# A change to a kernel

A Trainium2 kernel in Tile. Each change is traced through the code before it is run; then its result is given, and at the end why.

## The inputs

From the reference program:

~~~python
D_MODEL = 1024
BATCH = 1
SEQ = 1024
DEPTH = 2
D_BRANCH = D_MODEL
S5_GROUP = 16
S5_GROUPS = D_BRANCH // S5_GROUP
S5_STATE = 64
S5_DT_MIN = 1e-3
S5_DT_MAX = 1e-1
POOL_WINDOWS = (2, 4, 8, 16)
POOL_GROUP = D_BRANCH // len(POOL_WINDOWS)
CONV_EXPAND = 2
D_CONV = CONV_EXPAND * D_MODEL
CONV_WIDTH = 3
N_EVEN = (DEPTH + 1) // 2
N_ODD = DEPTH // 2
RMS_EPS = 1e-6
kernel_name = "hybrid_s5_pool_shortconv_trunk"
~~~

The reference program's inputs, by name, type and shape:

~~~text
x: float32 [1, 1024, 1024]
norm_g: float32 [2, 1024]
final_g: float32 [1024]
ev_w_in: float32 [1, 1024, 4096]
ev_w_out: float32 [1, 2048, 1024]
s5_a_re: float32 [1, 64, 64]
s5_a_im: float32 [1, 64, 64]
s5_log_dt: float32 [1, 64]
s5_b_re: float32 [1, 64, 64, 16]
s5_b_im: float32 [1, 64, 64, 16]
s5_c_re: float32 [1, 64, 16, 64]
s5_c_im: float32 [1, 64, 16, 64]
s5_d: float32 [1, 1024]
s5_w_glu: float32 [1, 1024, 2048]
s5_b_glu: float32 [1, 2048]
pool_w: float32 [1, 4, 256, 256]
pool_scale: float32 [1, 1024]
sc_w_in: float32 [1, 1024, 8192]
sc_conv_w: float32 [1, 3, 2048]
sc_conv_b: float32 [1, 2048]
sc_w_out: float32 [1, 2048, 1024]
~~~

## The kernel

This version passes the check below.

~~~python
import math
from contextlib import ExitStack
import concourse.bass as bass
import concourse.tile as tile
from concourse import mybir
from concourse._compat import with_exitstack
F32 = mybir.dt.float32
F32R = mybir.dt.float32r
I32 = mybir.dt.int32
AF = mybir.ActivationFunctionType
ALU = mybir.AluOpType
P = 128
T = 1024
D = 1024
NK = D // P
NG = 64
NH = 16
NJ = 8
NC = 128
EPS = 1e-6
MAGIC = 12582912.0
HOOK = None
@with_exitstack
def trunk(ctx: ExitStack, tc: tile.TileContext, a: dict, out: bass.AP):
    nc = tc.nc
    ctx.enter_context(tc.manual_schedule())
    cp = ctx.enter_context(tc.tile_pool(name="cp", bufs=1))
    ap_ = ctx.enter_context(tc.tile_pool(name="actp", bufs=1))
    wp = ctx.enter_context(tc.tile_pool(name="wp", bufs=2))
    sp = ctx.enter_context(tc.tile_pool(name="sp", bufs=1))
    dp = ctx.enter_context(tc.tile_pool(name="dp", bufs=1, space=bass.MemoryType.DRAM))
    ps_acc = ctx.enter_context(tc.tile_pool(name="ps_acc", bufs=3, space=bass.MemoryType.PSUM))
    ps_aux = ctx.enter_context(tc.tile_pool(name="ps_aux", bufs=2, space=bass.MemoryType.PSUM))
    V, A, G, PE, S = nc.vector, nc.scalar, nc.gpsimd, nc.tensor, nc.sync
    LD = nc.scalar
    ctr = [0]
    def slot(tag, shape, dtype=F32):
        ctr[0] += 1
        return sp.tile(shape, dtype, tag=tag, name=f"{tag}_{ctr[0]}")
    def blk(t):
        return t.rearrange("p (j c) -> p j c", j=NJ)
    vec = cp.tile([P, 112], F32, name="vec")
    S.dma_start(vec, a["vec"])
    g1, g2, gf, psc, bval, bgate = (vec[:, i * 8 : i * 8 + 8] for i in range(6))
    cw = [vec[:, 48 + 16 * i : 64 + 16 * i] for i in range(3)]
    cb = vec[:, 96:112]
    def acc_tile():
        ctr[0] += 1
        return ps_acc.tile([P, T], F32, tag="acc", name=f"acc_{ctr[0]}")
    def aux_tile():
        ctr[0] += 1
        return ps_aux.tile([P, 512], F32, tag="aux", name=f"aux_{ctr[0]}")
    act = {}
    def act_slot(k, shape):
        ctr[0] += 1
        return ap_.tile(shape, F32R, tag=f"a{k}", name=f"a{k}_{ctr[0]}")
    def act_tiles(k, shape=(T,)):
        t = act_slot(k, [P, 2, *shape])
        act[k] = (t[:, 0], t[:, 1])
        return act[k]
    def split_to(h, l, src, scale=None, e=None):
        if scale is None:
            A.activation(h, src, AF.Copy)
            (e or V).tensor_tensor(out=l, in0=src, in1=h, op=ALU.subtract)
        else:
            A.activation(h, src, AF.Copy, scale=scale)
            V.scalar_tensor_tensor(out=l, in0=src, scalar=scale, in1=h, op0=ALU.mult, op1=ALU.subtract)
    units = []
    class Unit:
        def __init__(self, src, mm, evac=None, cols=T, fetch=None):
            self.src, self.mm, self.evac, self.cols, self.fetch = src, mm, evac, cols, fetch
    def load(u):
        ctr[0] += 1
        u.raw = wp.tile([P, T], F32, tag="raw", name=f"raw_{ctr[0]}")
        LD.dma_start(u.raw[:, : u.cols], u.src)
    def wsplit(u):
        ctr[0] += 1
        u.hi = wp.tile([P, T], F32R, tag="whi", name=f"whi_{ctr[0]}")
        u.lo = wp.tile([P, T], F32R, tag="wlo", name=f"wlo_{ctr[0]}")
        c = u.cols
        split_to(u.hi[:, :c], u.lo[:, :c], u.raw[:, :c])
    def mm_k(u, acc, k, first, last, parts, wk=None):
        h, l = parts
        wk = k if wk is None else wk
        w1 = u.hi[:, wk * P : wk * P + P]
        w2 = u.lo[:, wk * P : wk * P + P]
        for i, (w, x) in enumerate(((w1, h), (w1, l), (w2, h))):
            for n in range(2):
                PE.matmul(acc[:, n * 512 : n * 512 + 512], lhsT=w, rhs=x[:, n * 512 : n * 512 + 512],
                          start=first and i == 0, stop=last and i == 2)
    def spread(work, n):
        done = 0
        for i in range(n):
            upto = (i + 1) * len(work) // n
            yield work[done:upto]
            done = upto
    def mm_full(u, work):
        u.acc = acc_tile()
        places = spread(work, NK - 1)
        for k in range(NK):
            if k:
                for f in next(places):
                    f()
            mm_k(u, u.acc, k, k == 0, k == NK - 1, act[k])
    pre, mids, post = {}, {}, {}
    def at(d, s, f):
        d.setdefault(s, []).append(f)
    def rms_work(sums_of, dst, n):
        nb = n // P
        def small():
            sums = sums_of()
            ps = aux_tile()
            for j in range(nb):
                for i, q in enumerate(sums):
                    PE.matmul(ps[:, j : j + 1], lhsT=q[:, j * P : j * P + P], rhs=ones[:, 0:1],
                              start=i == 0, stop=i == len(sums) - 1)
            av, y, t = (rsm[:, i, :nb] for i in range(3))
            ts(V, av, ps[:, :nb], 1.0 / D, ALU.mult, EPS, ALU.add)
            A.activation(y, av, AF.Sqrt)
            V.reciprocal(y, y)
            tt(V, t, av, y, ALU.mult)
            tt(V, t, t, y, ALU.mult)
            ts(V, t, t, -0.5, ALU.mult, 1.5, ALU.add)
            tt(V, y, y, t, ALU.mult)
            dg = dst().rearrange("p (a b) -> p a b", b=P)
            tt(V, dg, ident.unsqueeze(1).to_broadcast([P, nb, P]), y.unsqueeze(2).to_broadcast([P, nb, P]), ALU.mult)
        def rows():
            dg = dst()
            for i in range(0, n, 512):
                w = min(512, n - i)
                ps = aux_tile()
                PE.matmul(ps[:, :w], lhsT=ones, rhs=dg[:, i : i + w], start=True, stop=True)
                A.activation(dg[:, i : i + w], ps[:, :w], AF.Copy)
        return [small, rows]
    rs = {}
    ud = [dp.tile([P, NJ, NC], F32, name=f"ud{k}") for k in range(NK)]
    yd = [dp.tile([P, NJ, NC], F32, name=f"yd{k}") for k in range(NK)]
    sgad = [dp.tile([P, T], F32, name=f"sgad{k}") for k in range(NK)]
    ybd = [dp.tile([P, T], F32, name=f"ybd{k}") for k in range(NK)]
    hpd = [dp.tile([P, T], F32, name=f"hpd{k}") for k in range(NK)]
    y2d = dp.tile([16, P, T], F32, name="y2d")
    hrd = [dp.tile([P, T], F32, name=f"hrd{k}") for k in range(NK)]
    kd = dp.tile([NG, NH, 15, NH], F32, name="kd")
    con = cp.tile([P, 80], F32, name="con")
    ident = cp.tile([P, P], F32, name="ident")
    ones = cp.tile([P, P], F32, name="ones")
    G.memset(ones, 1.0)
    mask = con[:, 0:16]
    invc = con[:, 16:80]
    sgn = cp.tile([P, 1], F32, name="sgn")
    half_pi = cp.tile([P, 1], F32, name="half_pi")
    G.memset(half_pi, math.pi / 2)
    G.memset(sgn[0:64], 1.0)
    G.memset(sgn[64:128], -1.0)
    rsm = cp.tile([P, 3, 8], F32, name="rsm")
    psch = cp.tile([P, 8], F32, name="psch")
    bgh = cp.tile([P, 8], F32, name="bgh")
    LR = slot("LR", [P, 2, NG, 8])
    lreW = cp.tile([P, 2, 32], F32, name="lreW")
    limW = cp.tile([P, 2, 32], F32, name="limW")
    st1 = cp.tile([P, 2, 32], F32, name="st1")
    st2 = cp.tile([P, 2, 32], F32, name="st2")
    fri = cp.tile([P, 2, NG], F32, name="fri")
    s5 = {}
    def s5_loads_small():
        s5["tmp"] = slot("td0", [P, 32, NG])
        S.dma_start(s5["tmp"][:, 0:4], a["s5s"])
    def s5_loads():
        S.dma_start(ident, a["ident"])
        S.dma_start(con, a["con"])
        s5["P1"] = slot("t3", [P, NG, NH])
        s5["P2"] = slot("t4", [P, NG, NH])
        s5["C1"] = slot("C1", [P, NG, NH])
        S.dma_start(s5["P1"], a["bcat"])
        S.dma_start(s5["P2"], a["bswap"])
        S.dma_start(s5["C1"], a["ccat"])
    def tt(e, o, x, y, op):
        e.tensor_tensor(out=o, in0=x, in1=y, op=op)
    def ts(e, o, x, s1, op0, s2=None, op1=None):
        if s2 is None:
            e.tensor_scalar(out=o, in0=x, scalar1=s1, scalar2=None, op0=op0)
        else:
            e.tensor_scalar(out=o, in0=x, scalar1=s1, scalar2=s2, op0=op0, op1=op1)
    LN2HI = 0.693359375
    LN2LO = -2.12194440e-4
    EXPC = [1.0 / math.factorial(n) for n in range(2, 8)]
    def exp_ops(e, o, x, w):
        xc, k, r, q = w
        ki = q.bitcast(I32)
        ts(e, xc, x, -104.0, ALU.max, 89.0, ALU.min)
        ts(e, k, xc, 1.0 / math.log(2.0), ALU.mult, MAGIC, ALU.add)
        ts(e, k, k, -MAGIC, ALU.add)
        ts(e, r, k, -LN2HI, ALU.mult)
        tt(e, xc, xc, r, ALU.add)
        ts(e, r, k, -LN2LO, ALU.mult)
        tt(e, r, xc, r, ALU.add)
        ts(e, q, r, EXPC[5], ALU.mult, EXPC[4], ALU.add)
        for c in (EXPC[3], EXPC[2], EXPC[1], EXPC[0], 1.0, 1.0):
            tt(e, q, q, r, ALU.mult)
            ts(e, q, q, c, ALU.add)
        e.tensor_copy(o, q)
        ts(e, xc, k, 0.5, ALU.mult, MAGIC, ALU.add)
        ts(e, xc, xc, -MAGIC, ALU.add)
        tt(e, k, k, xc, ALU.subtract)
        for s in (xc, k):
            ts(e, r, s, 127.0, ALU.add, 8388608.0, ALU.mult)
            e.tensor_copy(ki, r)
            tt(e, o, o, q, ALU.mult)
    TWO_PI = 2.0 * math.pi
    C1PI = 6.28125
    C2PI = round((TWO_PI - C1PI) * 2.0**20) / 2.0**20
    C3PI = TWO_PI - C1PI - C2PI
    def cmul(e, ore, oim, ar, ai, br, bi, t):
        tt(e, t, ai, bi, ALU.mult)
        tt(e, ore, ar, br, ALU.mult)
        tt(e, ore, ore, t, ALU.subtract)
        tt(e, t, ai, br, ALU.mult)
        tt(e, oim, ar, bi, ALU.mult)
        tt(e, oim, oim, t, ALU.add)
    def s5_tables():
        e = G
        w = s5["tmp"]
        aR, aI, ldt = w[:, 0], w[:, 1], w[:, 2]
        dt, mag, ang, n, r, ab, sn, cs, lm1, den, rden, t, u = (w[:, i] for i in range(4, 17))
        work = [w[:, i] for i in range(17, 21)]
        tt(e, den, aR, aR, ALU.mult)
        tt(e, t, aI, aI, ALU.mult)
        tt(e, den, den, t, ALU.add)
        V.reciprocal(rden, den)
        exp_ops(e, dt, ldt, work)
        tt(e, ang, aI, dt, ALU.mult)
        ts(e, n, ang, 1.0 / TWO_PI, ALU.mult, MAGIC, ALU.add)
        ts(e, n, n, -MAGIC, ALU.add)
        tt_src = ang
        for c in (C1PI, C2PI, C3PI):
            ts(e, t, n, -c, ALU.mult)
            tt(e, r, tt_src, t, ALU.add)
            tt_src = r
        ts(e, r, r, -3.1415925, ALU.max, 3.1415925, ALU.min)
        A.activation(sn, r, AF.Sin)
        A.activation(ab, r, AF.Abs)
        A.activation(cs, ab, AF.Sin, bias=half_pi, scale=-1.0)
        tt(e, u, aR, dt, ALU.mult)
        exp_ops(e, mag, u, work)
        L = lambda ri, r0, r1: LR[:, ri, :, r0:r1]
        tt(e, LR[:, 0, :, 7], mag, cs, ALU.mult)
        tt(e, LR[:, 1, :, 7], mag, sn, ALU.mult)
        ts(e, lm1, LR[:, 0, :, 7], -1.0, ALU.add)
        tt(e, t, LR[:, 1, :, 7], aI, ALU.mult)
        tt(e, u, lm1, aR, ALU.mult)
        tt(e, u, u, t, ALU.add)
        tt(e, fri[:, 0], u, rden, ALU.mult)
        tt(e, t, lm1, aI, ALU.mult)
        tt(e, u, LR[:, 1, :, 7], aR, ALU.mult)
        tt(e, u, u, t, ALU.subtract)
        tt(e, fri[:, 1], u, rden, ALU.mult)
        tm = w[:, 21:29].rearrange("p a b -> p (a b)")
        tv = lambda m: tm[:, : 64 * m].rearrange("p (g m) -> p g m", m=m)
        bc = lambda x, m: x.to_broadcast([P, NG, m])
        cmul(e, L(0, 6, 7), L(1, 6, 7), L(0, 7, 8), L(1, 7, 8), L(0, 7, 8), L(1, 7, 8), tv(1))
        cmul(e, L(0, 4, 6), L(1, 4, 6), L(0, 6, 8), L(1, 6, 8), bc(L(0, 6, 7), 2), bc(L(1, 6, 7), 2), tv(2))
        cmul(e, L(0, 0, 4), L(1, 0, 4), L(0, 4, 8), L(1, 4, 8), bc(L(0, 4, 5), 4), bc(L(1, 4, 5), 4), tv(4))
        for i in range(2):
            p0 = slice(64 * i, 64 * i + 64)
            g0 = slice(32 * i, 32 * i + 32)
            for pl in range(2):
                e.tensor_copy(lreW[p0, pl], LR[p0, 0, g0, 0])
            ts(e, limW[p0, 0], LR[p0, 1, g0, 0], -1.0, ALU.mult)
            e.tensor_copy(limW[p0, 1], LR[p0, 1, g0, 0])
        s5["K"] = slot("K", [P, NG, NH])
        tt(e, s5["K"], mask.unsqueeze(1).to_broadcast([P, NG, NH]),
           w[:, 3].unsqueeze(2).to_broadcast([P, NG, NH]), ALU.mult)
        ts(e, s5["C1"], s5["C1"], sgn[:, 0:1], ALU.mult)
    def s5_b():
        P1, P2 = s5["P1"], s5["P2"]
        fr = fri[:, 0].unsqueeze(2).to_broadcast([P, NG, NH])
        fi = fri[:, 1].unsqueeze(2).to_broadcast([P, NG, NH])
        B1 = s5["B1"] = slot("B1", [P, NG, NH])
        B2 = s5["B2"] = slot("B2", [P, NG, NH])
        t = slot("t6", [P, NG, NH])
        ts(V, P2, P2, sgn[:, 0:1], ALU.mult, -1.0, ALU.mult)
        tt(V, t, P2, fi, ALU.mult)
        tt(V, B1, P1, fr, ALU.mult)
        tt(V, B1, B1, t, ALU.add)
        t = slot("t6", [P, NG, NH])
        tt(V, t, P1, fi, ALU.mult)
        tt(V, B2, P2, fr, ALU.mult)
        tt(V, B2, B2, t, ALU.subtract)
    IW = P + NH
    def z_ic():
        s5["IC"] = [slot(f"td{i}", [P, 8, IW]) for i in range(2)]
        for t in s5["IC"]:
            A.activation(t[:, :, 0:P], ident.unsqueeze(1).to_broadcast([P, 8, P]), AF.Copy)
    def z_build(k):
        gs = slice(8 * k, 8 * k + 8)
        Z = slot(f"t{2 + k % 2}", [P, 8, NH, NJ])
        t = slot(f"t{4 + k % 2}", [P, 8, NH, 7])
        sh = [P, 8, NH, 7]
        z = Z[:, :, :, 0:7]
        tt(G, t, s5["B2"][:, gs].unsqueeze(3).to_broadcast(sh), LR[:, 1, gs, 1:8].unsqueeze(2).to_broadcast(sh), ALU.mult)
        tt(V, z, s5["B1"][:, gs].unsqueeze(3).to_broadcast(sh), LR[:, 0, gs, 1:8].unsqueeze(2).to_broadcast(sh), ALU.mult)
        A.activation(Z[:, :, :, 7], s5["B1"][:, gs], AF.Copy)
        tt(G, z, z, t, ALU.add)
        A.activation(s5["IC"][k % 2][:, :, P:], s5["C1"][:, gs], AF.Copy)
        s5["Z", k] = Z.rearrange("p g h j -> p g (h j)")
    def t_work(k):
        def piece(g0, g1):
            if g0 == 0:
                s5["M", k] = slot(("t1", "t6")[k % 2], [P, 8, P])
            n = g1 - g0
            ps = aux_tile()
            v = ps[:, : IW * n].rearrange("p (g x) -> p g x", x=IW)
            for g in range(g0, g1):
                PE.matmul(v[:, g - g0], lhsT=s5["Z", k][:, g], rhs=s5["IC"][k % 2][:, g], start=True, stop=True)
            A.activation(s5["M", k][:, g0:g1], v[:, :, 0:P], AF.Copy)
            kk = s5["K"][:, 8 * k + g0 : 8 * k + g1]
            tt(V, kk, kk, v[:, :, P:], ALU.add)
        return [lambda: piece(0, 3), lambda: piece(3, 6), lambda: piece(6, 8)]
    def u_load(k, tag):
        t = slot(tag, [P, 8, NC])
        LD.dma_start(t, ud[k].rearrange("(g h) j c -> (h j) g c", g=8))
        s5["U"][k] = t
    def x_work(k):
        def piece(q):
            W, U = s5["W"], s5["U"][k]
            ps = aux_tile()
            for i in range(4):
                g = 4 * q + i
                PE.matmul(ps[:, i * P : i * P + P], lhsT=s5["M", k][:, g], rhs=U[:, g], start=True, stop=True)
            p0 = slice(64 * (k // 4), 64 * (k // 4) + 64)
            g0 = (k % 4) * 8 + 4 * q
            for ri in range(2):
                o = W[p0, ri, g0 : g0 + 4].rearrange("p a b -> p (a b)")
                if ri:
                    V.tensor_copy(o, ps[64:128])
                else:
                    A.activation(o, ps[0:64], AF.Copy)
        return [lambda: piece(0), lambda: piece(1)]
    def s5_kd():
        z = slot("t9", [P, 8, 112])
        V.memset(z, 0.0)
        S.dma_start(kd.rearrange("g h s x -> (g h) (s x)")[:, 128:240].rearrange("(p e) x -> p e x", e=8), z)
        for j in range(NJ):
            S.dma_start(kd[:, :, j, :].rearrange("g h x -> h g x"), s5["K"][j::NJ])
    def s5_scan():
        W = s5["W"]
        for c in range(1, NC):
            tt(G, st1, W[:, :, :, c - 1], lreW, ALU.mult)
            tt(G, st2, W[:, ::-1, :, c - 1], limW, ALU.mult)
            tt(G, W[:, :, :, c], W[:, :, :, c], st1, ALU.add)
            tt(G, W[:, :, :, c], W[:, :, :, c], st2, ALU.add)
    def y_prep(k):
        gs = slice(8 * k, 8 * k + 8)
        sh = [P, 8, 8, NH]
        Mo = slot(f"t{4 + k % 2}", sh)
        t = slot("t6", sh)
        for ri, dst in ((1, t), (0, Mo)):
            tt(G, dst, s5["C2" if ri else "C1"][:, gs].unsqueeze(2).to_broadcast(sh),
               LR[:, ri, gs, :].unsqueeze(3).to_broadcast(sh), ALU.mult)
        tt(G, Mo, Mo, t, ALU.add)
        s5["Mo", k] = Mo.rearrange("p g i x -> p g (i x)")
        Sq = slot(f"t{2 + k % 2}", [P, 8, NC])
        p0 = slice(64 * (k // 4), 64 * (k // 4) + 64)
        g0 = (k % 4) * 8
        for ri in range(2):
            A.activation(Sq[64 * ri : 64 * ri + 64], s5["W"][p0, ri, g0 : g0 + 8], AF.Copy)
        s5["Sq", k] = Sq
        u_load(k, f"t{8 - k % 2}")
    def mi_load(pk):
        Mi = slot(f"td{pk % 2}", [P, 16, P])
        for j in range(NJ):
            v = kd[16 * pk : 16 * pk + 16, :, j : j + 8, :]
            LD.dma_start(Mi[j::NJ], v.rearrange("g h s x -> h g (s x)"))
        s5["Mi", pk] = Mi
    def y_work(k):
        def piece(q):
            U, Mo, Sq, Mi = s5["U"][k], s5["Mo", k], s5["Sq", k], s5["Mi", k // 2]
            if q == 0:
                s5["Y", k] = slot(f"B{1 + k % 2}", [P, 8, NC])
                s5["gt"] = slot("K", [P, 2, 512])
            Y, w = s5["Y", k], s5["gt"][:, q]
            ps = aux_tile()
            for i in range(4):
                g = 4 * q + i
                PE.matmul(ps[:, i * P : i * P + P], lhsT=Mi[:, 8 * (k % 2) + g], rhs=U[:, g], start=True, stop=False)
                PE.matmul(ps[:, i * P + 1 : i * P + P], lhsT=Mo[:, g], rhs=Sq[:, g, 0 : NC - 1], start=False, stop=True)
            A.activation(w, ps, AF.Square)
            ts(V, w, w, 0.044715, ALU.mult, 1.0, ALU.add)
            tt(V, w, w, ps, ALU.mult)
            A.activation(w, w, AF.Tanh, scale=math.sqrt(2.0 / math.pi))
            V.scalar_tensor_tensor(out=Y[:, 4 * q : 4 * q + 4].rearrange("p a b -> p (a b)"), in0=w, scalar=1.0,
                                   in1=ps, op0=ALU.add, op1=ALU.mult)
        return [lambda: piece(0), lambda: piece(1)]
    def y_store(k):
        dst = yd[k].rearrange("(g h) j c -> h j g c", g=8)
        for i in range(NJ):
            S.dma_start(dst[:, NJ - 1 - i], s5["Y", k][NH * i : NH * i + NH])
    def evac_ua(m):
        def f(u):
            t = slot("t0", [P, T])
            tt(V, t, u.acc, rs["t"], ALU.mult)
            S.dma_start(ud[m].rearrange("p j c -> p (j c)"), t)
        return f
    def silu2(g, acc, th=None):
        th = acc if th is None else th
        tt(V, g, acc, rs["t"], ALU.mult)
        A.activation(th, g, AF.Tanh, scale=0.5)
        V.scalar_tensor_tensor(out=g, in0=th, scalar=1.0, in1=g, op0=ALU.add, op1=ALU.mult)
    def evac_ga(m):
        def f(u):
            g = slot("t0", [P, T])
            silu2(g, u.acc)
            S.dma_start(sgad[m], g)
        return f
    def shift_add(o, x, s):
        tt(V, o[:, s * P :], x[:, s * P :], x[:, : T - s * P], ALU.add) if s < 8 else None
        ob, xb = blk(o), blk(x)
        tt(V, ob[:, 0:s, 1:], xb[:, 0:s, 1:], xb[:, 8 - s : 8, 0 : P - 1], ALU.add)
        V.tensor_copy(ob[:, 0:s, 0:1], xb[:, 0:s, 0:1])
    pl = {}
    def evac_ub(m):
        gi, kk = m // 2, m % 2
        def f(u):
            w = 2 << gi
            x = slot(f"t{kk}", [P, T])
            tt(V, x, u.acc, rs["t"], ALU.mult)
            cur = x
            for lv in range(gi + 1):
                o = slot(f"t{2 + lv % 2}", [P, T])
                shift_add(o, cur, 1 << lv)
                cur = o
            p = slot("t4", [P, T])
            V.scalar_tensor_tensor(out=p, in0=cur, scalar=1.0 / w, in1=x, op0=ALU.mult, op1=ALU.subtract)
            iv = invc[:, 16 * gi : 16 * gi + 16].rearrange("p (j c) -> p j c", c=2)
            pb, xb, cbk = blk(p), blk(x), blk(cur)
            tt(V, pb[:, :, 0:2], cbk[:, :, 0:2], iv, ALU.mult)
            tt(V, pb[:, :, 0:2], pb[:, :, 0:2], xb[:, :, 0:2], ALU.subtract)
            if kk == 0:
                pl["h"] = slot("td0", [P, 2, T], F32R)
                pl["l"] = slot("td1", [P, 2, T], F32R)
            split_to(pl["h"][:, kk], pl["l"][:, kk], p)
        return f
    def evac_gb(m):
        def f(u):
            g = slot(f"t{5 + m % 2}", [P, T])
            silu2(g, u.acc, slot("t7", [P, T]))
            pl["g", m % 2] = g
        return f
    def mm_pool(u, work):
        u.accs = []
        for d in range(2):
            acc = acc_tile()
            for k in range(2):
                mm_k(u, acc, k, k == 0, k == 1, (pl["h"][:, k], pl["l"][:, k]), wk=2 * d + k)
            u.accs.append(acc)
    def evac_pool(gi):
        def f(u):
            for d in range(2):
                m = 2 * gi + d
                y = slot("t8" if d == 0 else "t4", [P, T])
                V.scalar_tensor_tensor(out=y, in0=u.accs[d], scalar=psch[:, m : m + 1], in1=pl["g", d],
                                       op0=ALU.mult, op1=ALU.mult)
                S.dma_start(ybd[m], y)
        return f
    D_ = {}
    def fetch(name, m, tags, src):
        def f():
            t = D_[name, m] = slot(tags[m % len(tags)], [P, T])
            LD.dma_start(t, src(m))
        return f
    def evac_fb(m):
        def f(u):
            x = D_["x", m]
            tt(V, x, u.acc, x, ALU.add)
            S.dma_start(hpd[m], x)
        return f
    HB = ("LR", "B1", "B2", "C1", "C2", "K", "t7", "t8")
    H0, H1 = slice(0, 512), slice(512, T)
    PARTS = {1: ("A11", "B11"), 6: ("S2", "T2"), 7: ("S3", "T3"), 5: ("S1", "T1"),
             2: ("A12", "B21"), 4: ("A22", "T4"), 3: ("S4", "B22")}
    ORDER = (1, 6, 7, 5, 2, 4, 3)
    op_ = {}
    def op_tiles(name):
        if name in ("B11", "T2"):
            if name == "B11":
                op_["big"] = slot("big", [P, 4, 4, 512], F32R)
            i = 0 if name == "B11" else 2
            op_[name] = (op_["big"][:, i], op_["big"][:, i + 1])
        elif name == "B21":
            op_[name] = tuple(slot(f"td{i}", [P, 4, 512], F32R) for i in range(2))
        else:
            i = 2 * ("T3", "T1", "T4", "B22").index(name)
            op_[name] = (act_slot(i, [P, 4, 512]), act_slot(i + 1, [P, 4, 512]))
    def op_split(name, k, src, scale=None, e=None):
        if k == 0:
            op_tiles(name)
        h, l = op_[name]
        split_to(h[:, k], l[:, k], src, scale, e)
    wring, bring = [0], [0, None]
    class Pair:
        def __init__(self, i, src, name, out, late, fetch=None):
            self.i, self.src, self.name, self.out, self.late, self.fetch = i, src, name, out, late, fetch
            self.bank, self.w, self.done = {}, {}, set()
        def load(self):
            self.raw = []
            for j in range(2):
                ctr[0] += 1
                t = slot(f"t{j}", [P, T]) if self.i % 2 else wp.tile([P, T], F32, tag="raw", name=f"raw_{ctr[0]}")
                LD.dma_start(t, self.src[j])
                self.raw.append(t)
            r0, r1 = self.raw
            self.a = {"A11": r0[:, H0], "A12": r0[:, H1], "A21": r1[:, H0], "A22": r1[:, H1]}
        def sums(self, i):
            if i not in (6, 7, 3):
                return
            a = self.a
            if i == 6:
                st = slot(f"t{2 + self.i % 2}", [P, 2, 512])
                a["S1"], a["S2"] = st[:, 0], st[:, 1]
                tt(G, a["S1"], a["A21"], a["A22"], ALU.add)
                tt(G, a["S2"], a["S1"], a["A11"], ALU.subtract)
            elif i == 7:
                a["S3"] = a["A11"]
                tt(G, a["S3"], a["A11"], a["A21"], ALU.subtract)
            else:
                a["S4"] = a["S2"]
                tt(G, a["S4"], a["A12"], a["S2"], ALU.subtract)
        def split(self, i):
            ctr[0] += 1
            t = wp.tile([P, 2, 512], F32R, tag=("whi", "wlo")[wring[0] % 2], name=f"ws_{ctr[0]}")
            wring[0] += 1
            self.w[i] = t
            split_to(t[:, 0], t[:, 1], self.a[PARTS[i][0]])
        def mm(self, i):
            if bring[0] % 2 == 0:
                bring[1] = acc_tile()
            bank = self.bank[i] = bring[1][:, (H0, H1)[bring[0] % 2]]
            bring[0] += 1
            h, l = op_[PARTS[i][1]]
            w = self.w[i]
            for k in range(4):
                w1, w2 = w[:, 0, k * P : k * P + P], w[:, 1, k * P : k * P + P]
                for j, (wt, x) in enumerate(((w1, h), (w1, l), (w2, h))):
                    PE.matmul(bank, lhsT=wt, rhs=x[:, k], start=k == 0 and j == 0, stop=k == 3 and j == 2)
        def post(self, i):
            bk = self.bank[i]
            if i == 1:
                self.o = [self.out(0), None]
                A.activation(self.o[0][:, H0], bk, AF.Copy)
            elif i == 6:
                tt(V, self.o[0][:, H1], self.o[0][:, H0], bk, ALU.add)
                if 2 in self.done:
                    self.first()
            elif i == 2:
                if 6 in self.done:
                    self.first()
            elif i == 7:
                self.o[1] = self.out(1)
                tt(V, self.o[1][:, H0], self.o[0][:, H1], bk, ALU.add)
            elif i == 5:
                tt(V, self.o[1][:, H1], self.o[1][:, H0], bk, ALU.add)
                tt(V, self.o[0][:, H1], self.o[0][:, H1], bk, ALU.add)
            elif i == 4:
                tt(V, self.o[1][:, H0], self.o[1][:, H0], bk, ALU.add)
                if self.fetch:
                    self.fetch()
            else:
                tt(V, self.o[0][:, H1], self.o[0][:, H1], bk, ALU.add)
            self.done.add(i)
            return self.late(self.o) if i == 3 else []
        def first(self):
            tt(V, self.o[0][:, H0], self.o[0][:, H0], self.bank[2], ALU.add)
    START = [(0, 1), (1, 1), (0, 2), (1, 2), (0, 6), (1, 6), (0, 7), (1, 7), (0, 5), (1, 5), (0, 4), (0, 3), (1, 4), (1, 3)]
    def run_pairs(pairs, work, pework, tail):
        seq = [(pairs[p], i) for p, i in START] + [(p, i) for p in pairs[2:] for i in ORDER]
        n = len(seq)
        later = []
        loads = {seq.index((p, 3)) - 1: pairs[p.i + 2] for p in pairs[:-2]}
        for t, (p, i) in enumerate(seq):
            for f in work.get(t, []):
                f()
            if t + 2 < n:
                seq[t + 2][0].split(seq[t + 2][1])
            if t + 4 < n:
                seq[t + 4][0].sums(seq[t + 4][1])
            if t:
                q, j = seq[t - 1]
                later += q.post(j)
            for f in tail.get(t - n + 7, []):
                f()
            for f in later[:2]:
                f()
            later = later[2:]
            if t in loads:
                loads[t].load()
            for f in pework.get(t, []):
                f()
            if HOOK: HOOK(f"{p.name}.{i}", t, nc)
            p.mm(i)
        def finish():
            q, j = seq[-1]
            for f in later + q.post(j):
                f()
        return finish
    def begin_pairs(pairs):
        for p, i in START[:2]:
            pairs[p].split(i)
    def glu_pair(m):
        def out(j):
            t = slot(HB[m] if j else ("t9", "t6")[m % 2], [P, T])
            if j:
                D_["ya", m] = t
            return t
        def fetch():
            D_["sga", m] = slot(f"t{4 + m % 2}", [P, T])
            LD.dma_start(D_["sga", m], sgad[m])
        def late(o):
            s, y = D_["sga", m], o[1]
            return [
                lambda: A.activation(o[0], o[0], AF.Tanh, bias=bgh[:, m : m + 1], scale=0.5),
                lambda: V.scalar_tensor_tensor(out=s, in0=o[0], scalar=1.0, in1=s, op0=ALU.add, op1=ALU.mult),
                lambda: V.scalar_tensor_tensor(out=y, in0=y, scalar=bval[:, m : m + 1], in1=s,
                                               op0=ALU.add, op1=ALU.mult),
            ]
        return Pair(m, (glu[8 + m], glu[m]), ("glu", m), out, late, fetch)
    ss2 = {}
    def evac_fa(m):
        def f(u):
            x = D_["hp", m]
            h = D_["h", m] = slot(HB[m], [P, T])
            tt(V, h, u.acc, x, ALU.add)
            S.dma_start(hrd[m], h)
            if m == 0:
                ss2["a"] = slot("t6", [P, T])
                A.activation(ss2["a"], h, AF.Square)
            else:
                q = slot(f"t{4 + m % 2}", [P, T])
                A.activation(q, h, AF.Square)
                tt(G, ss2["a"], ss2["a"], q, ALU.add)
        return f
    def fa_half(m, hs):
        u, x = units[idx["fa", m]], D_["hp", m]
        if hs is H0:
            D_["h", m] = slot(HB[m], [P, T])
            if m == 6:
                ss2["q"] = slot("t9", [P, 2, 512])
        h, q = D_["h", m], ss2["q"][:, m % 2]
        tt(V, h[:, hs], u.acc[:, hs], x[:, hs], ALU.add)
        A.activation(q, h[:, hs], AF.Square)
        tt(V, ss2["a"][:, hs], ss2["a"][:, hs], q, ALU.add)
        if hs is H1:
            S.dma_start(hrd[m], h)
    def mm_halves(hs):
        def f(u, work):
            places = spread(work, 15)
            us = [units[idx["fa", m]] for m in (6, 7)]
            for i, u in enumerate(us):
                if hs is H0:
                    u.acc = acc_tile()
                for k in range(NK):
                    if i or k:
                        for g in next(places):
                            g()
                    h, l = act[k]
                    w1, w2 = u.hi[:, k * P : k * P + P], u.lo[:, k * P : k * P + P]
                    for j, (w, x) in enumerate(((w1, h), (w1, l), (w2, h))):
                        PE.matmul(u.acc[:, hs], lhsT=w, rhs=x[:, hs], start=k == 0 and j == 0, stop=k == NK - 1 and j == 2)
        return f
    H_ = {}
    def x_pair(i):
        def late(v):
            H_["t"] = [None, None]
            c = H_["c"]
            def start(j):
                t = H_["t"][j] = slot(HB[2 + j], [P, T])
                n = 2 * i + j
                A.activation(t, v[j], AF.Identity, bias=cb[:, n : n + 1], scale=cw[2][:, n : n + 1])
            def tap(j, s):
                n = 2 * i + j
                t, w = H_["t"][j], cw[2 - s][:, n : n + 1]
                tb, vb = blk(t), blk(v[j])
                V.scalar_tensor_tensor(out=t[:, s * P :], in0=v[j][:, : T - s * P], scalar=w, in1=t[:, s * P :],
                                       op0=ALU.mult, op1=ALU.add)
                V.scalar_tensor_tensor(out=tb[:, 0:s, 1:], in0=vb[:, 8 - s :, 0 : P - 1], scalar=w, in1=tb[:, 0:s, 1:],
                                       op0=ALU.mult, op1=ALU.add)
            return [lambda: tt(G, v[1], v[1], c[1], ALU.mult), lambda: tt(V, v[0], v[0], c[0], ALU.mult),
                    lambda: start(0), lambda: tap(0, 1), lambda: tap(0, 2),
                    lambda: start(1), lambda: tap(1, 1), lambda: tap(1, 2)]
        return late
    def g_pair(i):
        def late(g):
            def one(j):
                th = slot(f"t{4 + j}", [P, T])
                A.activation(th, g[j], AF.Tanh, scale=0.5)
                V.scalar_tensor_tensor(out=g[j], in0=th, scalar=1.0, in1=g[j], op0=ALU.add, op1=ALU.mult)
                tt(G, H_["t"][j], H_["t"][j], g[j], ALU.mult)
            return [lambda: one(0), lambda: None, lambda: one(1)]
        return late
    def b_pair(i):
        def late(b):
            def one(j):
                tt(V, b[j], b[j], H_["t"][j], ALU.mult)
                S.dma_start(y2d[2 * i + j], b[j])
            return [lambda: one(0), lambda: one(1)]
        return late
    SC = (("c", 32, lambda i: lambda o: [], ("t9", HB[0])), ("x", 0, x_pair, ("t6", HB[1])),
          ("g", 48, g_pair, (HB[4], HB[5])), ("b", 16, b_pair, (HB[6], HB[7])))
    def sc_pair(i, j):
        key, base, kind, tags = SC[j]
        def out(r):
            if r == 0:
                H_[key] = [None, None]
            t = H_[key][r] = slot(tags[r], [P, T])
            return t
        return Pair(4 * i + j, (scin[base + 2 * i], scin[base + 2 * i + 1]), (key, i), out, kind(i))
    J_ = {}
    POOL_M = (1, 3, 5)
    def y2_load(half, n0, n1):
        if n0 == 0:
            J_["raw"] = slot("big", [P, 16, 512])
        LD.dma_start(J_["raw"][:, n0:n1], y2d[n0:n1, :, 512 * half : 512 * half + 512].rearrange("n p t -> p n t"))
    def y2_split(half, n, src=None):
        if n % 2 == 0:
            act_tiles(n // 2, (2, 512))
        h, l = act[n // 2]
        split_to(h[:, n % 2], l[:, n % 2], J_["raw"][:, n] if src is None else src, 0.5)
    def mm_j(m, kk, half):
        def f(u, work):
            if kk == 0:
                J_["acc"] = acc_tile()
            acc = u.acc = J_["acc"]
            places = spread(work, 3)
            for k in range(8):
                if k in (2, 4, 6):
                    for g in next(places):
                        g()
                n = kk * 8 + k
                h, l = act[n // 2]
                w1, w2 = u.hi[:, k * P : k * P + P], u.lo[:, k * P : k * P + P]
                for i, (w, x) in enumerate(((w1, h), (w1, l), (w2, h))):
                    PE.matmul(acc[:, 0:512], lhsT=w, rhs=x[:, n % 2], start=n == 0 and i == 0, stop=n == 15 and i == 2)
        return f
    def fetch_j(m, half):
        def f():
            t = J_["h", m] = slot(f"t{m % 2}", [P, 512])
            LD.dma_start(t, hrd[m][:, 512 * half : 512 * half + 512])
        return f
    def evac_j(m, half):
        def f(u):
            if m == 0 and half == 0:
                J_["td"] = slot("td0", [P, 4, 512])
            if m % 2 == 0:
                if half and m == 6:
                    J_["o", half, 3] = J_["td"][:, 0:2]
                else:
                    J_["o", half, m // 2] = slot(f"t{2 + 4 * half + m // 2}", [P, 2, 512])
            o = J_["o", half, m // 2][:, m % 2]
            tt(V, o, u.acc[:, 0:512], J_["h", m], ALU.add)
            q = J_["td"][:, 3 if m == 0 else 2]
            A.activation(q, o, AF.Square)
            if half and m in POOL_M:
                A.activation(o, o, AF.Copy, scale=gf[:, m : m + 1])
            if 0 < m < 7:
                tt(V, J_["td"][:, 3], J_["td"][:, 3], q, ALU.add)
        return f
    def j_rms():
        def sums():
            J_["rs"] = slot("rs", [P, 512])
            return [J_["td"][:, 3], J_["td"][:, 2]]
        return rms_work(sums, lambda: J_["rs"], 512)
    def j_norm(half, m, e=None):
        o = J_["o", half, m // 2][:, m % 2]
        if e is None:
            V.scalar_tensor_tensor(out=o, in0=o, scalar=gf[:, m : m + 1], in1=J_["rs"], op0=ALU.mult, op1=ALU.mult)
        else:
            tt(e, o, o, J_["rs"], ALU.mult)
        S.dma_start(out[m, :, 512 * half : 512 * half + 512], o)
    win, wout, glu, scin, scout, pw = a["win"], a["wout"], a["glu"], a["scin"], a["scout"], a["pw"]
    U_ = units.append
    idx = {}
    units_names = []
    def add(name, u):
        units_names.append(name)
        idx[name] = len(units)
        units.append(u)
    for m in range(8):
        add(("ua", m), Unit(win[m], mm_full, evac_ua(m)))
    ga = lambda m: add(("ga", m), Unit(win[8 + m], mm_full, evac_ga(m)))
    for m in range(2):
        ga(m)
    for gi in range(4):
        for m in (2 * gi, 2 * gi + 1):
            add(("ub", m), Unit(win[16 + m], mm_full, evac_ub(m)))
        for m in (2 * gi, 2 * gi + 1):
            add(("gb", m), Unit(win[24 + m], mm_full, evac_gb(m)))
        add(("pool", gi), Unit(pw[gi], mm_pool, evac_pool(gi), cols=512))
    for m in range(2, 8):
        ga(m)
    for m in range(8):
        add(("fb", m), Unit(wout[8 + m], mm_full, evac_fb(m),
                            fetch=fetch("x", m, ("t9", "rs"), lambda m: a["xT"][m])))
    glu_pairs = [glu_pair(m) for m in range(8)]
    for m in range(8):
        half = {6: H0, 7: H1}.get(m)
        add(("fa", m), Unit(wout[m], mm_halves(half) if half else mm_full, None if half else evac_fa(m),
                            fetch=fetch("hp", m, ("t2", "t3"), lambda m: hpd[m]) if m < 7 else None))
    sc_pairs = [sc_pair(i, j) for i in range(8) for j in range(4)]
    for half in range(2):
        for m in range(8):
            add(("j", half, m, 0), Unit(scout[m], mm_j(m, 0, half)))
            add(("j", half, m, 1), Unit(scout[8 + m], mm_j(m, 1, half), evac_j(m, half), fetch=fetch_j(m, half)))
    s5["U"] = {}
    def w_alloc():
        s5["W"] = slot("big", [P, 2, 32, NC])
    def at_mid(s, work):
        mids.setdefault(s, []).extend(work)
    at(pre, 4, s5_b)
    UT = ("t7", "t8", "t9")
    at(pre, 5, lambda: (z_ic(), z_build(0), z_build(1), u_load(0, UT[0])))
    at(pre, 6, w_alloc)
    for k in range(8):
        s = 6 + k // 2
        t, x = t_work(k), x_work(k - 1) if k else [lambda: None] * 2
        b = [lambda k=k: z_build(k + 2)] if k < 6 else []
        n = [lambda k=k: u_load(k + 1, UT[(k + 1) % 3])] if k < 7 else []
        at_mid(s, [*n, t[0], x[0], t[1], x[1], t[2], *b])
    at_mid(9, x_work(7))
    at(pre, 10, s5_kd)
    at(post, 9, s5_scan)
    def c2_load():
        s5["C2"] = slot("C2", [P, NG, NH])
        S.dma_start(s5["C2"], a["cswap"])
        ts(G, s5["C2"], s5["C2"], -1.0, ALU.mult)
    ysteps = [idx["ga", 3] + i for i in range(4)] + [idx["fb", 1] + i for i in range(4)]
    at(pre, 11, c2_load)
    for k in range(8):
        at(pre, ysteps[k] - 1, lambda k=k: y_prep(k))
        if k % 2 == 0:
            at(pre, ysteps[k] - 1, lambda k=k: mi_load(k // 2))
        at_mid(ysteps[k], y_work(k))
        at(pre, ysteps[k] + 1, lambda k=k: y_store(k))
    def yb_load(k):
        D_["yb", k] = slot(("t9", "t1", "t2", "t4", "t8")[k % 5], [P, T])
        LD.dma_start(D_["yb", k], ybd[k])
    def next_yb():
        for k in range(NK):
            if k == 0:
                for i in range(2, 5):
                    yb_load(i)
            if 0 < k < 4:
                yb_load(k + 4)
            h, l = act_tiles(k)
            split_to(h, l, D_["yb", k])
    def y_load():
        for k in (0, 4, 1, 5, 2, 6, 3, 7):
            D_["y", k] = slot(HB[k], [P, T])
            S.dma_start(D_["y", k], yd[k].rearrange("p j c -> p (j c)"))
    def tmps():
        D_["tmp"] = [slot(f"t{4 + i}", [P, 2, 512]) for i in range(2)]
    def tmp(k):
        return D_["tmp"][k // 2][:, k % 2]
    def y_ops(k):
        y0, y1 = D_["y", k], D_["y", k + 4]
        return [
            lambda: (op_split("B11", k, y0[:, H0], 0.5), tt(G, tmp(k), y1[:, H1], y0[:, H1], ALU.subtract)),
            lambda: (op_split("B21", k, y1[:, H0], 0.5), tt(V, y0[:, H0], y0[:, H0], tmp(k), ALU.add)),
            lambda: (op_split("T2", k, y0[:, H0], 0.5), tt(G, y0[:, H1], y1[:, H1], y0[:, H0], ALU.subtract)),
            lambda: tt(G, y1[:, H0], y1[:, H0], y0[:, H0], ALU.subtract),
        ]
    def next_ya(ks):
        for k in ks:
            h, l = act_tiles(k)
            split_to(h, l, D_["ya", k], 0.25)
    at(post, idx["fb", 0] - 1, next_yb)
    units[idx["fb", 0] - 1].fetch = lambda: [yb_load(k) for k in range(2)]
    f7 = idx["fb", 7]
    at(pre, f7 - 2, y_load)
    at(pre, f7 - 1, tmps)
    for k in range(4):
        at_mid(f7 - 1 + k // 2, [lambda k=k, i=i: y_ops(k)[i]() for i in range(4)])
    at(pre, f7, lambda: (glu_pairs[0].load(), glu_pairs[1].load()))
    at(post, f7, lambda: begin_pairs(glu_pairs))
    glu_work = {0: [lambda: units[f7].evac(units[f7])]}
    for k in range(4):
        at(glu_work, k // 2, lambda k=k: op_split("T3", k, tmp(k), 0.5))
        at(glu_work, 2 + k // 2, lambda k=k: op_split("T1", k, D_["y", k][:, H1], 0.5))
        at(glu_work, 4 + k // 2, lambda k=k: op_split("T4", k, D_["y", k + 4][:, H0], 0.5))
        at(glu_work, 7 + k // 2, lambda k=k: op_split("B22", k, D_["y", k + 4][:, H1], 0.5))
    fa0 = idx["fa", 0]
    def first_of(s):
        load(units[s])
        load(units[s + 1])
    glu_tail = {1: [lambda: first_of(fa0)], 4: [lambda: next_ya((0, 1))], 5: [lambda: next_ya((2, 3))],
                6: [lambda: wsplit(units[fa0])]}
    f6, f7a = idx["fa", 6], idx["fa", 7]
    def h_part(k, hs):
        h = D_["h", k]
        V.scalar_tensor_tensor(out=h[:, hs], in0=h[:, hs], scalar=g2[:, k : k + 1], in1=rs["t"][:, hs],
                               op0=ALU.mult, op1=ALU.mult)
    def h_b11(k):
        h_part(k, H0)
        op_split("B11", k, D_["h", k][:, H0])
    def h_b21(k):
        h_part(k + 4, H0)
        op_split("B21", k, D_["h", k + 4][:, H0], e=G if k % 2 else V)
    def h_diff(k):
        V.scalar_tensor_tensor(out=tmp(k), in0=D_["h", k + 4][:, H1], scalar=g2[:, k + 4 : k + 5],
                               in1=D_["h", k][:, H1], op0=ALU.mult, op1=ALU.subtract)
    def h_t2(k):
        b = D_["h", k][:, H0]
        tt(V if k % 2 else G, tmp(k), tmp(k), rs["t"][:, H1], ALU.mult)
        tt(V, b, b, tmp(k), ALU.add)
        op_split("T2", k, b)
    def h_t1(k):
        h_part(k + 4, H1)
        tt(G, D_["h", k][:, H1], D_["h", k + 4][:, H1], D_["h", k][:, H0], ALU.subtract)
    def h_t4(k):
        tt(G, D_["h", k + 4][:, H0], D_["h", k + 4][:, H0], D_["h", k][:, H0], ALU.subtract)
    def h_gain():
        for k in range(4):
            h = D_["h", k][:, H1]
            A.activation(h, h, AF.Copy, scale=g2[:, k : k + 1])
    def rs_new():
        rs["t"] = slot("rs", [P, T])
    rms2 = [rms_work(lambda hs=hs: [ss2["a"][:, hs]], lambda hs=hs: rs["t"][:, hs], 512) for hs in (H0, H1)]
    at(pre, f6, fetch("hp", 7, ("t2", "t3"), lambda m: hpd[m]))
    at_mid(f6, [lambda: None] * 3 + [lambda: (sc_pairs[0].load(), sc_pairs[1].load())] + [lambda: None] * 2 + [h_gain]
           + [lambda: None] * 2 + [lambda: fa_half(6, H0)] + [lambda: None] * 5)
    at(pre, f7a, lambda: (rs_new(), fa_half(7, H0)))
    at_mid(f7a, [lambda: None] * 3 + [lambda: (rms2[0][0](), tmps(), h_diff(0), h_diff(1))] + [lambda: None] * 4
           + [lambda: (fa_half(6, H1), h_diff(2), begin_pairs(sc_pairs))] + [lambda: None] * 2
           + [lambda: (rms2[0][1](), [h_b11(k) for k in range(4)])] + [lambda: None] * 3)
    sc_work = {0: [lambda: fa_half(7, H1), lambda: h_diff(3)], 1: []}
    for k in range(4):
        at(sc_work, k // 2, lambda k=k: h_b21(k))
        at(sc_work, 4, lambda k=k: h_t2(k))
        at(sc_work, 5, lambda k=k: op_split("T3", k, tmp(k)))
        at(sc_work, 6, lambda k=k: h_t1(k))
        at(sc_work, 7, lambda k=k: op_split("T1", k, D_["h", k][:, H1]))
        at(sc_work, 7, lambda k=k: h_t4(k))
        at(sc_work, 8, lambda k=k: op_split("T4", k, D_["h", k + 4][:, H0]))
        at(sc_work, 9, lambda k=k: op_split("B22", k, D_["h", k + 4][:, H1]))
    sc_pe = {1: [rms2[1][0]], 3: [rms2[1][1]]}
    jA, jB = idx["j", 0, 0, 0], idx["j", 1, 0, 0]
    sc_tail = {1: [lambda: first_of(jA)],
               2: [lambda: [y2_load(0, n, n + 2) for n in range(0, 14, 2)]],
               4: [lambda: [y2_split(0, n) for n in range(4)]],
               5: [lambda: [y2_split(0, n) for n in range(4, 8)]],
               6: [lambda: wsplit(units[jA])]}
    at(pre, jA + 3, lambda: [y2_load(1, n, n + 4) for n in range(0, 16, 4)])
    at(post, jB - 2, lambda: [y2_split(1, n) for n in range(8)])
    at(post, jB - 1, lambda: [y2_split(1, n) for n in range(8, 16)])
    at_mid(jB + 1, j_rms())
    for m in range(8):
        at(pre, jB + 3 + m, lambda m=m: j_norm(0, m))
    xs = slot("big", [P, NK, T])
    for i in range(3):
        ctr[0] += 1
        u = units[i]
        if i < 2:
            u.raw = wp.tile([P, T], F32, tag="raw", name=f"raw_{ctr[0]}")
            u.hi = wp.tile([P, T], F32R, tag="whi", name=f"whi_{ctr[0]}")
            u.lo = wp.tile([P, T], F32R, tag="wlo", name=f"wlo_{ctr[0]}")
        else:
            u.raw, u.hi, u.lo = slot("t0", [P, T]), slot("t1", [P, T], F32R), slot("td1", [P, T], F32R)
    def x_in(k, n0=0, n1=T):
        S.dma_start(xs[:, k, n0:n1], a["xT"][k, :, n0:n1])
    def w_in(i, c0, c1):
        S.dma_start(units[i].raw[:, c0:c1], win[i, :, c0:c1])
    def x_split(k, n0=0, n1=T):
        h, l = act_tiles(k) if n0 == 0 else act[k]
        g = g1[:, k : k + 1]
        A.activation(h[:, n0:n1], xs[:, k, n0:n1], AF.Copy, scale=g)
        V.scalar_tensor_tensor(out=l[:, n0:n1], in0=xs[:, k, n0:n1], scalar=g, in1=h[:, n0:n1],
                               op0=ALU.mult, op1=ALU.subtract)
    def w_split(i, c0, c1):
        u = units[i]
        split_to(u.hi[:, c0:c1], u.lo[:, c0:c1], u.raw[:, c0:c1])
    ssq = slot("t8", [P, T])
    def sq_x(k):
        if k == 0:
            A.activation(ssq, xs[:, k], AF.Square)
        else:
            q = slot(f"t{6 + k % 2}", [P, T])
            A.activation(q, xs[:, k], AF.Square)
            tt(V, ssq, ssq, q, ALU.add)
    warm = cp.tile([P, 1], F32, name="warm")
    A.activation(warm, ones[:, 0:1], AF.Tanh)
    wps = aux_tile()
    for i in range(14):
        PE.matmul(wps[:, 0:P], lhsT=ones, rhs=ones, start=True, stop=True)
    x_in(0, 0, 512)
    w_in(0, 0, 256)
    x_in(0, 512, T)
    x_in(1)
    w_in(1, 0, 256)
    w_in(2, 0, 256)
    x_in(2)
    s5_loads_small()
    for kp in range(1, 4):
        for i in range(3):
            w_in(i, 256 * kp, 256 * kp + 256)
        for k in (2 * kp + 1, 2 * kp + 2):
            if k < 8:
                x_in(k)
    s5_loads()
    x_split(0, 0, 512)
    w_split(0, 0, 256)
    x_split(0, 512, T)
    w_split(1, 0, 256)
    w_split(2, 0, 256)
    x_split(1)
    x_split(2)
    for kp in range(1, 4):
        for i in range(3):
            w_split(i, 256 * kp, 256 * kp + 256)
        for k in (2 * kp + 1, 2 * kp + 2):
            if k < 8:
                x_split(k)
            sq_x(k - 3)
    for k in range(6, 8):
        sq_x(k)
    for i in range(3, 5):
        load(units[i])
    ts(V, psch, psc, 0.5, ALU.mult)
    ts(V, bgh, bgate, 0.5, ALU.mult)
    for i in range(3):
        units[i].acc = acc_tile()
    rs["t"] = slot("rs", [P, T])
    s5_tables()
    rw = rms_work(lambda: [ssq], lambda: rs["t"], T)
    for k in range(NK):
        if k >= 6:
            rw[k - 6]()
        for i in range(3):
            mm_k(units[i], units[i].acc, k, k == 0, k == NK - 1, act[k])
    wsplit(units[3])
    def steps(s0, s1, first):
        for s in range(s0, s1):
            u = units[s]
            if s + 1 < s1:
                wsplit(units[s + 1])
            if s + 2 < s1:
                load(units[s + 2])
            if u.fetch:
                u.fetch()
            if s == s0:
                first()
            elif units[s - 1].evac:
                units[s - 1].evac(units[s - 1])
            for f in pre.get(s, []):
                f()
            if HOOK: HOOK(s, units_names[s], nc)
            u.mm(u, mids.get(s, []))
            for f in post.get(s, []):
                f()
    N = len(units)
    steps(3, fa0, lambda: [units[i].evac(units[i]) for i in range(3)])
    end = run_pairs(glu_pairs, glu_work, {}, glu_tail)
    next_ya((4, 5))
    steps(fa0, jA, lambda: (end(), next_ya((6, 7))))
    end2 = run_pairs(sc_pairs, sc_work, sc_pe, sc_tail)
    for n in range(8, 12):
        y2_split(0, n)
    def first_j():
        end2()
        for n in range(12, 16):
            y2_split(0, n, H_["b"][n - 14][:, H0] if n > 13 else None)
    steps(jA, N, first_j)
    units[N - 1].evac(units[N - 1])
    for f in j_rms():
        f()
    for m in (0, 1, 2, 4, 3, 6, 7, 5):
        j_norm(1, m, G if m in POOL_M else None)
def kernel(**inputs):
    import numpy as np
    import concourse.bacc as bacc
    from concourse.bass_utils import run_bass_kernel_spmd
    x = {k: np.asarray(v) for k, v in inputs.items()}
    f32 = np.float32
    def units_of(w):
        k, m = w.shape
        return np.ascontiguousarray(w.reshape(k // P, P, m // P, P).transpose(2, 1, 0, 3)).reshape(m // P, P, k)
    def cols(v):
        return v.reshape(-1, P).T
    A_, B_ = x["s5_a_re"][0], x["s5_a_im"][0]
    both = lambda m: np.concatenate([m, m], axis=0)
    pgh = lambda m: m.transpose(1, 0, 2)
    bre, bim = pgh(x["s5_b_re"][0]), pgh(x["s5_b_im"][0])
    cre, cim = x["s5_c_re"][0].transpose(2, 0, 1), x["s5_c_im"][0].transpose(2, 0, 1)
    ngp = np.zeros((P, 4, NG), f32)
    ngp[:, 0] = both(A_.T)
    ngp[:, 1] = both(B_.T)
    ngp[:, 2] = x["s5_log_dt"][0][None, :]
    ngp[:, 3] = np.repeat(x["s5_d"][0].reshape(NG, NH).T, NJ, axis=0)
    con = np.zeros((P, 80), f32)
    for h in range(NH):
        con[h * NJ + NJ - 1, h] = 1.0
    for gi in range(4):
        for j in range(NJ):
            for c in range(2):
                con[:, 16 + 16 * gi + 2 * j + c] = f32(1.0) / f32(min(8 * c + j + 1, 2 << gi))
    bglu = x["s5_b_glu"][0]
    vec = np.concatenate(
        [cols(x["norm_g"][0]), cols(x["norm_g"][1]), cols(x["final_g"]), cols(x["pool_scale"][0]),
         cols(bglu[:D]), cols(bglu[D:])]
        + [cols(x["sc_conv_w"][0][i]) for i in range(3)] + [cols(x["sc_conv_b"][0])], axis=1)
    xt = x["x"][0].reshape(NC, NJ, D).transpose(2, 1, 0).reshape(NK, P, T)
    arrays = {
        "xT": xt,
        "vec": vec,
        "con": con,
        "ident": np.eye(P, dtype=f32),
        "s5s": ngp,
        "bcat": np.concatenate([bre, bim], axis=0),
        "bswap": np.concatenate([bim, bre], axis=0),
        "ccat": np.concatenate([cre, cim], axis=0),
        "cswap": np.concatenate([cim, cre], axis=0),
        "win": units_of(x["ev_w_in"][0]),
        "wout": np.concatenate([units_of(x["ev_w_out"][0][:D]), units_of(x["ev_w_out"][0][D:])], axis=0),
        "glu": units_of(x["s5_w_glu"][0]),
        "pw": x["pool_w"][0].reshape(4, 2, P, 2, P).transpose(0, 2, 3, 1, 4).reshape(4, P, 512),
        "scin": units_of(x["sc_w_in"][0]),
        "scout": np.concatenate([units_of(x["sc_w_out"][0][:D]), units_of(x["sc_w_out"][0][D:])], axis=0),
    }
    arrays = {k: np.ascontiguousarray(v) for k, v in arrays.items()}
    nc = bacc.Bacc("TRN2", target_bir_lowering=False, num_devices=1)
    aps = {k: nc.dram_tensor(f"in_{k}", v.shape, mybir.dt.from_np(v.dtype), kind="ExternalInput").ap()
           for k, v in arrays.items()}
    out = nc.dram_tensor("out_t", (NK, P, T), F32, kind="ExternalOutput").ap()
    with tile.TileContext(nc) as tc:
        trunk(tc, aps, out)
    r = run_bass_kernel_spmd(nc, [{f"in_{k}": v for k, v in arrays.items()}], core_ids=[0])
    got = r.results[0]["out_t"]
    return np.ascontiguousarray(got.reshape(D, NJ, NC).transpose(2, 1, 0)).reshape(1, T, D)
~~~

## The check

Each version is built for the chip and then run in the instruction-level simulator with its race detector on. The run must end, and the outputs must be finite and agree with the reference within bounds. A version can fail by a data race, a semaphore race, a deadlock, NaN or inf, wrong values, a read of memory that it has not written, or a refusal by the build. The simulator fills memory that was never written with NaN and refuses most reads of bytes that still belong to an earlier tile. Tile gives a tile its slot at its first write; tiles of one tag take their slots in the order in which the code first writes them, while other ready work may be reordered; a deadlock over slots is found when the kernel is built. The race detector takes semaphore waits and drains, with what follows from them, as order. Queue order serves between TensorE's matmuls and transposes, except in the row-tile case below; on another engine it does not order a compute instruction's write after an earlier compute instruction's read, whatever the distance. It also counts as data races, when nothing orders them, two engines on one PSUM bank and 32-partition quadrant, reads included; two matmuls from different row tiles of one tiling mode into one bank and quadrant; and two Pool instructions in which different Q7 cores both read or both write the same 16 partitions, the cores being counted from each operand's start partition. A wait on an engine's compute instruction covers its earlier compute instructions. Most reads of SBUF or PSUM bytes last written under another tensor's name are refused, padding included.

## Change 1, to the kernel above

~~~diff
--- before.py
+++ after.py
@@ -496,7 +496,7 @@
             op_tiles(name)
         h, l = op_[name]
         split_to(h[:, k], l[:, k], src, scale, e)
-    wring, bring = [0], [0, None]
+    wring, bring = [0], [0, [None] * 3]
     class Pair:
         def __init__(self, i, src, name, out, late, fetch=None):
             self.i, self.src, self.name, self.out, self.late, self.fetch = i, src, name, out, late, fetch
@@ -532,9 +532,10 @@
             self.w[i] = t
             split_to(t[:, 0], t[:, 1], self.a[PARTS[i][0]])
         def mm(self, i):
-            if bring[0] % 2 == 0:
-                bring[1] = acc_tile()
-            bank = self.bank[i] = bring[1][:, (H0, H1)[bring[0] % 2]]
+            r = bring[0] % 6
+            if r < 3:
+                bring[1][r] = acc_tile()
+            bank = self.bank[i] = bring[1][r % 3][:, (H0, H1)[r // 3]]
             bring[0] += 1
             h, l = op_[PARTS[i][1]]
             w = self.w[i]
@@ -575,6 +576,7 @@
         seq = [(pairs[p], i) for p, i in START] + [(p, i) for p in pairs[2:] for i in ORDER]
         n = len(seq)
         later = []
+        bring[0] = 0
         loads = {seq.index((p, 3)) - 1: pairs[p.i + 2] for p in pairs[:-2]}
         for t, (p, i) in enumerate(seq):
             for f in work.get(t, []):
~~~

### Trace

1. The diff, hunk by hunk.
 - `bring = [0, [None] * 3]`: the second element becomes a list of three PSUM tiles.
 - `Pair.mm`: `r = bring[0] % 6`; `acc_tile()` runs for r = 0, 1, 2. The bank is tile `r % 3`, half H0 for r < 3 and H1 for r ≥ 3. It touches tag `acc` (3 bufs, `[P, 1024]` F32, two banks each).
 - `run_pairs`: `bring[0] = 0` at each start.

2. Indices. For t = 0..5 the choices are tile0.H0, tile1.H0, tile2.H0, tile0.H1, tile1.H1, tile2.H1. At t = 6 tile0 is replaced, at t = 7 tile1, at t = 8 tile2. A half is 512 F32 = 2048 bytes, one bank, so each matmul group keeps its own bank. `start=k == 0 and j == 0` clears bits over only that bank, as the Trainium skill says of PSUM, so tile0.H1 at t = 3 leaves tile0.H0 intact. List indices stay in 0..2, and each entry is filled at r < 3 before r + 3 reads it.

3. Is a tile re-created while a reader of its old holder is still to be emitted? Most banks are read in `post`, which is emitted at t + 1, before that step's `p.mm(i)`. An H1 bank written at t + 3 is read at t + 4, and its tile is replaced at t + 6. That leaves two steps.

4. Deferred reads: `post(2)` reads only `if 6 in self.done`. START places (0,2) at t = 2, (1,2) at 3, (0,6) at 4, (1,6) at 5.
 - Pair 0: bank[2] is tile2.H0. `first()` comes with `post(6)` at t = 5, and tile2 is replaced at t = 8.
 - Pair 1: bank[2] is tile0.H1. `post(1,6)` comes at t = 6, and tile0 is replaced at t = 6 too. Within the step, `later += q.post(j)` stands above `p.mm(i)`, and `acc_tile()` is inside `mm`. At that point `done` of pair 1 holds 2, added at t = 4, so `first()` is emitted there. The margin is zero steps, yet the read precedes the new tile's first write, and the old tile's release covers that read.

5. Could this wait form a ring? mm(6) on PE waits for VectorE's `first()`, which needs mm(3), while the preceding V add needs mm(5). VectorE work ahead of it in step 6 includes `split` for t = 8. `whi`/`wlo` give four split tiles, so that one waits on mm(4). The operand splits at t ≤ 6 wait on earlier matmuls. All those PE instructions precede mm(6), so the ring does not close.

6. Middle trip, t = 14..20: one pair in ORDER (1,6,7,5,2,4,3). Here 6 is done before 2, so bank[2], written at t = 18 (r = 0), is read at t = 19. Its tile is replaced at 24. Later pairs behave alike whatever the phase, since each bank is read one step after it is written.

7. Entry into glu. The slots hold the accumulators of fb5, fb6 and fb7. New tiles now come at t = 0, 1, 2 instead of 0, 2, 4. fb7's evacuation is in `glu_work[0]`, emitted before mm(0), and fb6's is earlier.

8. Entry into sc. The fa6 and fa7 tiles are live through both halves. `fa_half(6, H1)` is emitted inside f7a, and `fa_half(7, H1)` is in `sc_work[0]`, ahead of mm(0). Earlier claims at t = 1 and 2 therefore still follow all readers. `rms2[1]` uses `aux` tiles and reads no accumulator.

9. Exits. glu has 8·7 = 56 matmul groups and sc has 32·7 = 224; both leave 2 modulo 6. The final two groups create tile0 and tile1 and write only H0. The unwritten H1 halves are never read. `end()` and `end2()` run in `first()` before `u.mm`, so the last bank's read is emitted before the next `acc_tile()`. fa0 or the first j unit takes the slot of tile2, whose last read was long before. The reset makes the sc phase begin at r = 0, so no stale glu tile is indexed.

10. Bank conflicts: while PE writes tile0.H1 at t = 3, ScalarE or VectorE may read a different half, which is another bank. Writing a bank anew happens only under a fresh tile, after the release of the old one. The release taken with H0 at t = 6 also covers old H1 readers, so the H1 write at t = 9 on PE stands behind that wait.

11. Forecast: no fault is found. The riskiest access is pair 1's `first()` on tile0.H1 at t = 6. The line that closes it is `later += q.post(j)`, placed before `p.mm(i)`. Values and operand sets are unchanged; only bank choice moves.

Verdict before the run: it passes the check (chance of passing: 93 in 100).

### Result

The version passed the check.

## Why change 1 passed

A near version deadlocked:

~~~text
DeadlockException: Deadlock detected!
Tile acc_641_5984 (needed by I-5985, InstMatmult from kernel.py::668) is waiting for a slot of tag 'acc' of pool 'ps_acc' (bufs=3); all of that tag's slots are held by acc_587_5513, acc_590_5533, acc_634_5947.
If the tiles on a line above must be live at the same time, raise bufs= for their tag or give some of them another tag.
  line 1132, in kernel: with tile.TileContext(nc) as tc:
~~~

From that version to this one:

~~~diff
--- before.py
+++ after.py
@@ -577,4 +577,5 @@
         n = len(seq)
         later = []
+        bring[0] = 0
         loads = {seq.index((p, 3)) - 1: pairs[p.i + 2] for p in pairs[:-2]}
         for t, (p, i) in enumerate(seq):
~~~

The easiest place to break is the hand-over from the glu pairs to the sc pairs. The glu run makes 8·7 = 56 groups, and 56 mod 6 = 2. Its last two groups create tiles at r = 0 and r = 1. Here `bring[0] = 0` makes the sc run start at r = 0, so `bring[1][r] = acc_tile()` replaces all three entries before any H1 half is used.

The near version lacks only that line. Its sc run would start at r = 2, then at r = 3 and 4 write H1 of the two last glu tiles. Those writes keep both tiles live across all fa units. Counting names from the code fits: between the last two glu tiles stand the `sga` fetch in `post(4)` and `wsplit(units[fa0])`, which raises `ctr` once for its two tiles. That is two names, hence acc_587 and acc_590. One slot remains. It serves the full fa units in turn, but `mm_halves` needs fa6 and fa7 together. The pair loads take six names after acc_634, so acc_641 is fa7 and acc_634 is fa6, still held for its H1 half. The rule comes from the message and the check: three slots, and a tile keeps its slot until its last access.

Inside a run, `later += q.post(j)` precedes `p.mm(i)`, so even pair 1's deferred `first()` is emitted before tile0 is replaced.

On a chip. No chip run of this version is shown, and a pass in the simulator leaves that open.

The trace in hindsight. The forecast was right. Step 9 decided it: 56 mod 6 and 224 mod 6 are both 2, and the reset means "no stale glu tile is indexed". It did not follow the stale entries into the fa units, where `mm_halves` needs two slots at once, which the near version's message shows. Step 4 correctly closed the zero-step margin at t = 6, and step 8 correctly placed both fa readers before mm(0). Step 9 overstates one point: the last read of tile2 is in `post(2)`, emitted one group before the run's last, and so not "long before". This does no harm, since that read still precedes the next unit's `acc_tile()`. The pass settles, for the simulator, the ring doubted in step 5 and the bank overlap in step 10. No step rested on left-out lines.

To carry over. When a ring of tiles kept in shared state is lengthened, take its counter modulo the new period at each phase boundary, and check that the next phase does not touch old tiles while the code between needs their slots.
